# A change to a kernel

A Trainium2 kernel in Tile. Each change is traced through the code before it is run; then its result is given, and at the end why.

## The inputs

From the reference program:

~~~python
D_MODEL = 1024
BATCH = 1
SEQ = 512
DEPTH = 2
DEC_BATCH = 8
DEC_SEQ = 8
PAST_LEN = 256
PAGE_SIZE = 128
BRANCH_WIDTH = D_MODEL // 2
N_BRANCH = 3
S5_WIDTH = BRANCH_WIDTH
S5_GROUP = 16
S5_GROUPS = S5_WIDTH // S5_GROUP
S5_STATE = 64
FOX_HEAD_DIM = 64
FOX_HEADS = BRANCH_WIDTH // FOX_HEAD_DIM
FOX_WIDTH = FOX_HEADS * FOX_HEAD_DIM
Q_BLOCK = 128
SSD_WIDTH = BRANCH_WIDTH
SSD_HEAD_DIM = 64
SSD_HEADS = SSD_WIDTH // SSD_HEAD_DIM
SSD_GROUPS = 2
SSD_STATE = 128
SSD_CONV = 4
SSD_CHUNK = 128
SSD_CONV_DIM = SSD_WIDTH + 2 * SSD_GROUPS * SSD_STATE
D_IN = N_BRANCH * D_MODEL + S5_WIDTH + 3 * FOX_WIDTH + FOX_HEADS + SSD_WIDTH + SSD_CONV_DIM + SSD_HEADS
D_FF = ((8 * D_MODEL // 3 + 127) // 128) * 128
N_EXPERTS = 8
TOP_K = 2
D_FF_EXPERT = D_MODEL
N_DENSE = (DEPTH + 1) // 2
N_MOE = DEPTH // 2
ALPHA = (2 * DEPTH) ** 0.25
BETA = (8 * DEPTH) ** -0.25
LN_EPS = 1e-5
RMS_EPS = 1e-5
kernel_name = 'hybrid_s5_fox_ssd_decoder_step'
~~~

The reference program's inputs, by name, type and shape:

~~~text
x_prompt: float32 [1, 512, 1024]
x_sample: float32 [8, 8, 1024]
cache_k: float32 [2, 20, 128, 8, 64]
cache_v: float32 [2, 20, 128, 8, 64]
cache_logf: float32 [2, 20, 128, 8]
page_table: int32 [8, 2]
state_s5_re: float32 [2, 8, 32, 64]
state_s5_im: float32 [2, 8, 32, 64]
state_conv: float32 [2, 8, 3, 1024]
state_ssd: float32 [2, 8, 8, 64, 128]
w_in: float32 [2, 1024, 6672]
b_gate: float32 [2, 3, 1024]
b_fgate: float32 [2, 8]
s5_lam_re: float32 [2, 32, 64]
s5_lam_im: float32 [2, 32, 64]
s5_log_dt: float32 [2, 32]
s5_b_re: float32 [2, 32, 64, 16]
s5_b_im: float32 [2, 32, 64, 16]
s5_c_re: float32 [2, 32, 16, 64]
s5_c_im: float32 [2, 32, 16, 64]
s5_d: float32 [2, 512]
s5_w_glu: float32 [2, 512, 512]
s5_b_glu: float32 [2, 512]
ssd_conv_w: float32 [2, 4, 1024]
ssd_conv_b: float32 [2, 1024]
ssd_dt_bias: float32 [2, 8]
ssd_a_log: float32 [2, 8]
ssd_d: float32 [2, 8]
ssd_norm_w: float32 [2, 512]
w_branch_s5: float32 [2, 512, 1024]
w_branch_fox: float32 [2, 512, 1024]
w_branch_ssd: float32 [2, 512, 1024]
w_o: float32 [2, 1024, 1024]
ln1_g: float32 [2, 1024]
ln1_b: float32 [2, 1024]
ln2_g: float32 [2, 1024]
ln2_b: float32 [2, 1024]
ffn_w_gate: float32 [1, 1024, 2816]
ffn_w_up: float32 [1, 1024, 2816]
ffn_w_down: float32 [1, 2816, 1024]
moe_w_router: float32 [1, 1024, 8]
moe_b_router: float32 [1, 8]
moe_w_gate: float32 [1, 8, 1024, 1024]
moe_w_up: float32 [1, 8, 1024, 1024]
moe_w_down: float32 [1, 8, 1024, 1024]
~~~

## The kernel

This version passes the check below. Parts that the changes do not touch are left out, as marked.

~~~python
import math
from contextlib import ExitStack
import concourse.bass as bass
import concourse.tile as tile
from concourse import mybir
from concourse._compat import with_exitstack
F32 = mybir.dt.float32
F32R = mybir.dt.float32r
I32 = mybir.dt.int32
U32 = mybir.dt.uint32
AF = mybir.ActivationFunctionType
OP = mybir.AluOpType
AX = mybir.AxisListType
ET = mybir.EngineType
PSUM = bass.MemoryType.PSUM
DRAM = bass.MemoryType.DRAM
P = 128
D = 1024
NP_ = 512
NB, NS = 8, 8
T = NP_ + NB * NS
HF = T // 2
# ... lines 23 to 28 left out
NE, FE = 8, 1024
CAP = 192
FLAG, SLAG = 2, 1
@with_exitstack
def decoder_step(ctx, tc, A, O):
    nc = tc.nc
    act, dve, pool, pe, sp = nc.scalar, nc.vector, nc.gpsimd, nc.tensor, nc.sync
    consts = ctx.enter_context(tc.tile_pool(name="consts", bufs=1))
    wk = ctx.enter_context(tc.tile_pool(name="wk", bufs=2))
    ps = ctx.enter_context(tc.tile_pool(name="ps", bufs=1, space=PSUM))
    dr = ctx.enter_context(tc.tile_pool(name="dr", bufs=1, space=DRAM))
    xx = ctx.enter_context(ExitStack())
    xp_ = xx.enter_context(tc.tile_pool(name="xx", bufs=1))
    wp = xx.enter_context(tc.tile_pool(name="wp", bufs=2))
    ctx.enter_context(tc.manual_schedule(engines={ET.SP}))
    cur = {}
    def U(tag, shape, dt=F32, name="u"):
        return cur["pool"].tile(shape, dt, name=name, tag=tag, bufs=cur["bufs"][tag])
# ... lines 47 to 50 left out
    def phase(name, **bufs):
        st_ = ExitStack()
        cur["pool"] = st_.enter_context(tc.tile_pool(name=name, bufs=1, reuse_waits="tile"))
        cur["bufs"] = bufs
        return st_
    def W5(name="w"):
        return U("W", [P, 512], F32, name)
    def V5(name="v"):
        return wk.tile([P, 512], F32, name=name, tag="v5", bufs=4)
    def MM(n=HF, name="mm"):
        return ps.tile([P, 512], F32, name=name, tag="mm", bufs=2)
    def PX(name="px"):
        return ps.tile([P, 512], F32, name=name, tag="px", bufs=2)
    def PA(name="pa"):
        return ps.tile([P, 512], F32, name=name, tag="pa", bufs=1)
    def PF(name="pf"):
        return ps.tile([P, 512], F32, name=name, tag="pf", bufs=2)
    def P5(name="p5"):
        return ps.tile([P, 512], F32, name=name, tag="p5", bufs=1)
    def cp(out, in_):
        return act.activation(out, in_, AF.Copy)
    def mul(e, out, a, b):
        e.tensor_tensor(out, a, b, op=OP.mult)
    def add(e, out, a, b):
        e.tensor_tensor(out, a, b, op=OP.add)
    def sub(e, out, a, b):
        e.tensor_tensor(out, a, b, op=OP.subtract)
    def stt(out, a, s, b, op0, op1):
        dve.scalar_tensor_tensor(out, a, s, b, op0=op0, op1=op1)
    def split(hi, lo, src, scale=1.0):
# ... lines 81 to 87 left out
    def bc(ap, axis, n):
        u = ap.unsqueeze(axis)
        shp = list(u.shape)
        shp[axis] = n
        return u.to_broadcast(shp)
    def dexp(out, x, n):
        ki_ = wk.tile([P, 80], I32, name="eki", bufs=1)
        f = wk.tile([P, 3, 80], F32, name="ef", bufs=1)
# ... lines 96 to 107 left out
    pool.iota(jp, pattern=[[1, P]], base=0, channel_multiplier=-1)
# ... lines 109 to 115 left out
    ones = br[:, 0:P]
# ... lines 117 to 120 left out
    pool.iota(pidx, pattern=[[0, 1]], base=0, channel_multiplier=1)
# ... lines 122 to 126 left out
    pool.iota(lb, pattern=[[1, 8], [0, 8]], base=0, channel_multiplier=0)
# ... lines 128 to 140 left out
    pool.iota(e8, pattern=[[1, 8]], base=0, channel_multiplier=0)
# ... lines 142 to 144 left out
    tokid = consts.tile([P, 5], I32, name="tokid")
    pool.iota(tokid, pattern=[[P, 5]], base=0, channel_multiplier=1)
    dve.tensor_scalar(blkc, e8[:64], pb[:64], None, op0=OP.is_equal)
    qv = wk.tile([P, 512], I32, name="qv", tag="v5", bufs=4)[:64, 0:64]
    pool.iota(qv, pattern=[[8, 8], [1, 8]], base=0, channel_multiplier=-1)
# ... lines 150 to 154 left out
    eps = consts.tile([P, 2], F32, name="eps")
# ... lines 156 to 162 left out
    sp.dma_start(out=pgt, in_=pt_flat.unsqueeze(0).to_broadcast([P, 16]))
# ... lines 164 to 167 left out
        dve.tensor_tensor(t, t, pidx.to_broadcast([P, 16]), op=OP.add)
# ... lines 169 to 171 left out
    def tr(out, in_, n):
        pe.transpose(out, in_, ident[:n, :n])
    def load_x():
        xs = A["x_sample"].rearrange("b t d -> (b t) d")
        for i in range(5):
            n = P if i < 4 else 64
            src = A["x_prompt"][0, i * P:(i + 1) * P, :] if i < 4 else xs
            xt = U("A", [P, D], name="xt")
            sp.dma_start(out=xt[:n], in_=src)
            for k0 in (0, 4):
                pt = PX("xp")
                pv = pt.rearrange("p (k t) -> p k t", k=4)
# ... lines 184 to 187 left out
    WB = dict(pool=wp, wr=3, wh=4, wl=4)
    def wt_(shape, dt, tag):
        return WB["pool"].tile(shape, dt, name=tag, tag=tag, bufs=WB[tag])
    def wload(src, c0, ncol, kt):
        raw = wt_([P, 8, P], F32, "wr")
        sp.dma_start(out=raw[:, :kt, :ncol], in_=src[:, c0:c0 + ncol].rearrange("(k p) c -> p k c", p=P))
        return raw
    def wsplit(raw, ncol, kt):
        w = []
        for a in range(0, kt, 4):
            n = min(4, kt - a)
            hi = wt_([P, 4, P], F32R, "wh")
            lo = wt_([P, 4, P], F32R, "wl")
# ... lines 201 to 211 left out
    HS = (slice(0, HF), slice(HF, T))
    def colblocks(src, c0, ncol, kt, x, evac, by_half=False):
        for hs in (((0,), (1,)) if by_half else ((0, 1),)):
# ... lines 215 to 220 left out
    X = (xh, xl)
# ... lines 222 to 242 left out
    def s5_prep(l):
        e = dve
        lam = V5("lam")[:16, 0:256].rearrange("p (i n) -> p i n", i=2)
        for i, nm in enumerate(("s5_lam_re", "s5_lam_im")):
# ... lines 247 to 254 left out
        sp.dma_start(out=dl, in_=A["s5_d"][l].rearrange("(g c) -> g c", c=16))
        pt = P5()
# ... lines 257 to 266 left out
        lr, li, dt, th, mag, kf, r, rc, wv, sn, cs, ar, ai, nr, den, qr, qi, t1 = [sm[:, i] for i in range(18)]
# ... lines 268 to 285 left out
        for src, off, dst in ((r, 0.0, sn), (r, math.pi / 2, cs)):
# ... lines 287 to 322 left out
        for i, nm in enumerate(("s5_b_re", "s5_b_im")):
# ... lines 324 to 327 left out
        for i, nm in enumerate(("s5_c_re", "s5_c_im")):
# ... lines 329 to 331 left out
        pt = P5()
# ... lines 333 to 336 left out
        for i in range(2):
            t_ = V5("bbd").rearrange("p (g a c) -> p g a c", g=16, a=2)
# ... lines 339 to 342 left out
        for q in range(4):
# ... lines 344 to 347 left out
            t_ = t256[:, 0:4]
# ... lines 349 to 378 left out
            for a in range(2):
                g0 = a * 16 + q * 4
# ... lines 381 to 388 left out
    def s5_scan_and_out(l, us):
# ... lines 390 to 394 left out
        V = [UA([P, 16, 73], name=f"V{i}") for i in range(2)]
# ... lines 396 to 399 left out
        for i, nm in enumerate(("state_s5_re", "state_s5_im")):
# ... lines 401 to 409 left out
        for q in range(4):
            bm = UA([P, 4, 2, P], name="bmu")
            act.dma_start(out=bm, in_=BD[l][:, q * 4:q * 4 + 4])
            for i in range(2):
                pt = P5()
                pv = pt[:, :288].rearrange("p (g k) -> p g k", g=4)
# ... lines 416 to 449 left out
        for b in range(1, 8):
            C = [bc(V[i][:, :, 8 + b * 8], 2, 7) for i in range(2)]
# ... lines 452 to 485 left out
        for q in range(4):
# ... lines 487 to 489 left out
            for a in range(2):
# ... lines 491 to 493 left out
                pv = pt[:, :288].rearrange("p (g k) -> p g k", g=4)
# ... lines 495 to 537 left out
    class V2:
        def __init__(self, ts):
            self.ts = ts
# ... lines 541 to 546 left out
    prm = [consts.tile([P, 104], F32, name=f"prm{l}") for l in range(2)]
    tokp = [consts.tile([P, 32], F32, name=f"tokp{l}") for l in range(2)]
    R_BG, R_L1G, R_L1B, R_L2G, R_L2B, R_CW, R_CB, R_GLU, R_NW = 0, 24, 32, 40, 48, 56, 88, 96, 100
    def load_params(l):
        rows = V5("prow")[:104, 0:P]
        for nm, r0, n in (("b_gate", R_BG, 24), ("ln1_g", R_L1G, 8), ("ln1_b", R_L1B, 8), ("ln2_g", R_L2G, 8),
                          ("ln2_b", R_L2B, 8), ("ssd_conv_w", R_CW, 32), ("ssd_conv_b", R_CB, 8),
                          ("s5_b_glu", R_GLU, 4), ("ssd_norm_w", R_NW, 4)):
# ... lines 555 to 558 left out
        pt = PX()
# ... lines 560 to 565 left out
        for i, nm in enumerate(("b_fgate", "ssd_dt_bias", "ssd_a_log", "ssd_d")):
# ... lines 567 to 570 left out
    def mixer(l):
        w_in = A["w_in"][l]
        raw = wload_fd(w_in)
# ... lines 574 to 576 left out
        mm3(o, w, 8, X, HS, m=16)
        for h in range(2):
            cp(fd[:, HS[h]], o[h])
        pt = PX()
        pv = pt[:, :80].rearrange("p (i c) -> p i c", c=16)
# ... lines 582 to 613 left out
        pt = PX()
        for j0 in (0, 4):
# ... lines 616 to 629 left out
        colblocks(w_in, C_U, 512, 8, X, ev_u, by_half=(l == 1))
# ... lines 631 to 638 left out
    def dense(src, c0, kt, x, hs=(0, 1)):
# ... lines 640 to 643 left out
    def kqv(l, w_in):
# ... lines 645 to 653 left out
        for j in range(4):
            cs = slice(j * P, (j + 1) * P)
# ... lines 656 to 675 left out
    def fox(l):
# ... lines 677 to 682 left out
        pt = PF()
# ... lines 684 to 687 left out
        pt = PF()
# ... lines 689 to 694 left out
        def front(hp, h, i):
# ... lines 696 to 703 left out
            hs = slice((h % 2) * 64, (h % 2) * 64 + 64)
# ... lines 705 to 708 left out
            s_ = W5("s")
# ... lines 710 to 717 left out
        def back(hp, h, i, s_):
# ... lines 719 to 721 left out
            hs = slice((h % 2) * 64, (h % 2) * 64 + 64)
# ... lines 723 to 747 left out
    def fox_sample(l):
# ... lines 749 to 754 left out
        off = lambda i: bass.IndirectOffsetOnAxis(ap=pgi[l][:, i:i + 1], axis=0)
# ... lines 756 to 763 left out
        def front(bp):
# ... lines 765 to 770 left out
            for k in range(4):
                for h2 in range(2):
                    hs = slice(h2 * 64, h2 * 64 + 64)
# ... lines 774 to 778 left out
            sc = ptS[:, :320]
            for e in range(2):
                b = 2 * bp + e
                kpg = []
                for g in range(2):
                    t_ = SW("kpg")
# ... lines 785 to 787 left out
                for i in range(2):
# ... lines 789 to 793 left out
                    t_ = SW("kk")
# ... lines 795 to 797 left out
                for k in range(4):
                    pe.matmul(se[:, 0:256], lhsT=qb[:, k * P + e * 64:k * P + e * 64 + 64],
                              rhs=kk[k // 2][:, (k % 2) * 256:(k % 2) * 256 + 256], start=(k == 0), stop=False,
                              skip_group_check=True)
                pe.matmul(se[:, 0:128], lhsT=lx[:, 2 * e], rhs=strict, start=False, stop=False, skip_group_check=True)
                pe.matmul(se[:, 0:256], lhsT=lx[:, 2 * e + 1], rhs=br[:, 128:384], start=False, stop=False,
                          skip_group_check=True)
# ... lines 805 to 817 left out
            s_ = SW("ss")
# ... lines 819 to 822 left out
        def back(bp, r_):
            s_, vpg = r_
# ... lines 825 to 841 left out
            for h2 in range(2):
                hs = slice(h2 * 64, h2 * 64 + 64)
# ... lines 844 to 846 left out
    def conv(l, w_in):
        pr = prm[l]
# ... lines 849 to 851 left out
        def ev_x(j, h, o):
            if h == 0:
                xpt[j] = wk.tile([P, 603], F32, name="xp", tag="xp", bufs=4)
# ... lines 855 to 866 left out
            t_ = wk.tile([P, T], F32, name="cvt", tag="xp", bufs=4)
# ... lines 868 to 878 left out
        for j0 in (0, 4):
# ... lines 880 to 882 left out
            t_ = SW("cvo")
            cp(t_[:27], pt[:27])
            pool.dma_start(out=O[7][l, 0, :, j0 * P:j0 * P + 512], in_=t_[0:3])
            pool.dma_start(out=O[14][l].rearrange("b j c -> (b j) c")[:, j0 * P:j0 * P + 512], in_=t_[3:27])
    def ssd(l):
        lf = S["lf"]
        adt = wk.tile([P, 5, 8], F32, name="adt", bufs=1)
        mul(dve, adt, lf[:, :, 1, :], bc(tokp[l][:, 16:24], 1, 5))
        pt = PX()
        for i, m in enumerate((tri, strict, ones)):
# ... lines 893 to 895 left out
        pt = PX()
        for i, m in enumerate((tri_b, strict_b)):
# ... lines 898 to 900 left out
        hsrc = A["state_ssd"][l].rearrange("b (a h) p n -> a (h p) b n", h=2)
        h0s = [U("T", [P, 2, 8, P], name="h0s") for g in range(2)]
# ... lines 903 to 908 left out
        for i in range(5):
            n = P if i < 4 else 64
            ts = slice(i * P, i * P + n)
# ... lines 912 to 918 left out
            pt = PX()
            for j in range(4):
                tr(pt[:n, j * P:(j + 1) * P], XC(j), P)
            xd, xdd, bt, yt = SW("xd"), SW("xdd"), SW("bt"), SW("yt")
            mul(dve, v8(xd[:n]), v8(pt[:n]), bc(dt[:n, i], 2, 64))
            mul(dve, v8(yt[:n]), v8(pt[:n]), bc(tokp[l][:n, 24:32], 2, 64))
            mul(pool, v8(xdd[:n]), v8(xd[:n]), bc(es[:n], 2, 64))
            pt = PX()
            for g in range(2):
                tr(pt[:n, g * P:(g + 1) * P], XC(4 + g), P)
# ... lines 929 to 932 left out
            mul(dve, gm, pt[:n, 256:512].rearrange("p (g l) -> p g l", g=2)[:, :, :n], bc(mtri[:n, :n], 1, 2))
            yd = P5("yd")
            for g in range(2):
                ma = SW("ma")
                mav = ma[:n].rearrange("p (h s) -> p h s", h=4)[:, :, :n]
                mul(pool, mav, bc(mstr[:n, :n], 1, 4), bc(adt[:n, i, g * 4:g * 4 + 4], 2, n))
                pd = PX()
# ... lines 940 to 945 left out
                mul(dve, mtv, mtv, bc(gm[:, g], 1, 4))
# ... lines 947 to 950 left out
            if i:
# ... lines 952 to 959 left out
                mul(dve, v8(dx[:n]), v8(yo[:n]), bc(ea[:n], 2, 64))
                add(dve, yt[:n], yt[:n], dx[:n])
            pt = PX()
            ptv = pt.rearrange("p (j t) -> p j t", j=4)
            for j in range(4):
                tr(ptv[:, j, :n], yt[:n, j * P:(j + 1) * P], n)
# ... lines 966 to 968 left out
            if i < 4:
                pt = PX()
# ... lines 971 to 976 left out
                else:
                    mul(dve, v8(sn), v8(st), bc(ex[:, 2, i], 2, 64))
                    add(dve, sn, sn, pt)
                st = sn
            if i == 3:
                pt = PX()
                for j in range(4):
                    tr(pt[:, j * P:(j + 1) * P], st[:, j * P:(j + 1) * P], P)
                t_ = SW("sto")
                cp(t_, pt)
                pool.dma_start(out=O[8][l, 0].rearrange("(a h) p n -> (h p) a n", h=2),
# ... lines 988 to 994 stand in the diff
            t_ = wk.tile([P, HF], F32, name="zt_", tag="h288", bufs=4)
            act.activation(t_, o, AF.Tanh, scale=0.5)
            stt(t_, t_, 1.0, o, OP.add, OP.mult)
            y_ = y2[j // 2][:, j % 2, HS[h]]
            mul(dve, y_, y_, t_)
        colblocks(w_in, C_Z, 512, 8, X, ev_z)
        yh = [U("C", [P, 2, T], F32R, name=f"ysh{i}") for i in range(2)]
# ... lines 1002 to 1011 stand in the diff
            for j in range(4):
                y_ = y2[j // 2][:, j % 2, HS[h]]
                mul(dve, y_, y_, rs)
                nw = pr[:, R_NW + j:R_NW + j + 1]
                act.activation(yh[j // 2][:, j % 2, HS[h]], y_, AF.Copy, scale=nw)
                stt(yl[j // 2][:, j % 2, HS[h]], y_, nw, yh[j // 2][:, j % 2, HS[h]].bitcast(F32), OP.mult, OP.subtract)
        return YV(yh, yl)
    def ssd_sample(l, adt, XC, xdd, bt, yo, h0s):
        adx = SW("adx")
        pool.tensor_copy(adx[:64].rearrange("p (h d) -> p h d", h=8), bc(adt[:64, 4, :], 2, 64))
        pt = PX()
# ... lines 1023 to 1027 left out
        for g in range(2):
# ... lines 1029 to 1031 left out
            pool.tensor_copy(bass.AP(tensor=cm.tensor, offset=cm.offset, ap=[cm.ap[0], [72, 8], [1, 8]]),
                             XC(6 + g).rearrange("p (b t) -> p b t", b=8))
            bmks = []
            for bh in range(2):
                bmk = SW("bmk")
                mul(pool, bmk[:64].rearrange("p (b n) -> p b n", b=4), bc(bt[:64, g * P:(g + 1) * P], 1, 4),
                    bc(blkc[:, bh * 4:bh * 4 + 4], 2, P))
                bmks.append(bmk)
            for q in range(2):
                hp = 2 * g + q
                t_ = h0s[g][:, q]
                for b4 in range(2):
                    pt = PX()
                    for e in range(4):
                        tr(pt[:, e * P:(e + 1) * P], t_[:, 4 * b4 + e, :], P)
# ... lines 1047 to 1052 left out
                for bh in range(2):
                    pt = PX()
                    pe.matmul(pt, lhsT=xdd[:64, hp * P:(hp + 1) * P], rhs=bmks[bh][:64], start=True, stop=True)
                    hv = t_[:, bh * 4:bh * 4 + 4, :]
                    mul(dve, hv, hv, bc(eto[:, hp, bh * 4:bh * 4 + 4], 2, P))
                    add(dve, hv, hv, pt.rearrange("p (b n) -> p b n", b=4))
                act.dma_start(out=hdst[hp], in_=t_)
    def wload_fd(w_in):
        raw = wt_([P, 8, P], F32, "wr")
        for i, c in enumerate((C_FG, C_DT)):
            sp.dma_start(out=raw[:, :, i * 8:(i + 1) * 8], in_=w_in[:, c:c + 8].rearrange("(k p) c -> p k c", p=P))
        return raw
    def gated(l, br_, j, yv):
        w_in = A["w_in"][l]
        wb = A[("w_branch_s5", "w_branch_fox", "w_branch_ssd")[br_]][l]
        o = dense(w_in, br_ * 1024 + j * P, 8, X)
        t = []
        for h in range(2):
            t.append(wk.tile([P, HF], F32, name="gt", tag="h288", bufs=4))
            c0 = R_BG + br_ * 8 + j
            act.activation(t[h], o[h], AF.Tanh, scale=0.5, bias=prm[l][:, c0:c0 + 1])
        o = dense(wb, j * P, 4, yv)
        for h in range(2):
            stt(t[h], t[h], 1.0, o[h], OP.add, OP.mult)
        return t
    def merge5(l, yv):
        for j in range(8):
            t = gated(l, 0, j, yv)
            for h in range(2):
                act.dma_start(out=MD[l][j, :, HS[h]], in_=t[h])
    def merge(l, yf, ys, mhl):
        for j in range(8):
            m5 = wk.tile([P, T], F32, name="m5", tag="xp", bufs=4)
            pool.dma_start(out=m5, in_=MD[l][j])
            for br_, y in ((1, yf), (2, ys)):
                t = gated(l, br_, j, y)
                for h in range(2):
                    add(dve, m5[:, HS[h]], m5[:, HS[h]], t[h])
            for h in range(2):
                split(mhl[0][:, j, HS[h]], mhl[1][:, j, HS[h]], m5[:, HS[h]])
    def load_yf(l):
        yh, yl = [[U("C", [P, 2, T], F32R, name=f"yf{q}{i}") for i in range(2)] for q in "hl"]
        for j in range(4):
            t = wk.tile([P, T], F32, name="yft", tag="xp", bufs=4)
            pool.dma_start(out=t, in_=FD[l][j])
            split(yh[j // 2][:, j % 2], yl[j // 2][:, j % 2], t)
        return YV(yh, yl)
    def hilo(y):
        yh = [UA([P, 2, T], F32R, name=f"yh{i}") for i in range(2)]
        yl = [UA([P, 2, T], F32R, name=f"yl{i}") for i in range(2)]
        for i in range(2):
            for k in range(2):
                split(yh[i][:, k], yl[i][:, k], y[i][:, k])
        return YV(yh, yl)
    def xsum(h, j):
# ... lines 1108 to 1145 stand in the diff
        hq = {}
        def front(f, hs):
            wg = wsplit(wload(wg_, f * P, P, 8), P, 8)
            og = [MM()[:, :HF] for h in hs]
            mm3(og, wg, 8, X, [HS[h] for h in hs])
            wu = wsplit(wload(wu_, f * P, P, 8), P, 8)
            ou = [PF()[:, :HF] for h in hs]
            mm3(ou, wu, 8, X, [HS[h] for h in hs])
            if f not in hq:
                hq[f] = U("H", [P, 2, T], F32R, name="hq")
            for h, g_, u_ in zip(hs, og, ou):
                sg = wk.tile([P, HF], F32, name="sg", tag="h288", bufs=4)
                act.activation(sg, g_, AF.Silu)
                mul(dve, sg, sg, u_)
                split(hq[f][:, 0, HS[h]], hq[f][:, 1, HS[h]], sg)
        class HV:
            def __init__(self, p_, f0):
                self.p, self.f0 = p_, f0
            def __getitem__(self, key):
                p_, k, s_ = key
                return hq[self.f0 + k][p_, self.p, s_]
        r = None
        for c, (f0, f1) in enumerate(((0, 8), (8, 15), (15, NF))):
            lead = 3 if c == 0 else 0
            for h in range(2 if lead else 0):
                for f in range(lead):
                    front(f, (h,))
            for f in range(f0 + lead, f1):
                front(f, (0, 1))
            if r is None:
# ... lines 1176 to 1181 stand in the diff
                        b = min(a + 8, f1)
                        w = wsplit(wload(wd_[a * P:b * P], j * P, P, b - a), P, b - a)
                        mm3(o, w, b - a, (HV(0, a), HV(1, a)), [HS[h] for h in hs], st=(a == f0), sp_=(b == f1))
                    for h, o_ in zip(hs, o):
                        r_ = r[j // 2][:, j % 2, HS[h]]
                        if c == 0:
# ... lines 1188 to 1203 stand in the diff
        s5_prep(0)
# ... lines 1205 to 1241 stand in the diff
        ix = sc[:, 80:120].bitcast(U32).rearrange("p (a b) -> p a b", a=5)
        for i in range(5):
            dve.max(mx[:, i], L[:, i])
            dve.max_index(ix[:, i], mx[:, i], L[:, i])
        ef = sc[:, 120:130].rearrange("p (a b) -> p a b", a=2)
        dve.tensor_copy(ef, ix[:, :, 0:2].rearrange("p i c -> p c i"))
        oh = sc[:, 130:210].rearrange("p (a b c) -> p a b c", a=2, b=5)
        for c in range(2):
            dve.tensor_tensor(oh[:, c], bc(e8f, 1, 5), bc(ef[:, c], 2, 8), op=OP.is_equal)
            dve.memset(oh[64:, c, 4], 0.0)
        cnt = sc[:, 210:250].rearrange("p (a b) -> p a b", a=5)
        add(dve, cnt, oh[:, 0], oh[:, 1])
        ls = sc[:, 250:298].rearrange("p (a b) -> p a b", a=6)
        dve.memset(ls[:, 0], 0.0)
        for i in range(5):
            add(dve, ls[:, i + 1], ls[:, i], cnt[:, i])
        pt = PX()
        pe.matmul(pt[:, :40], lhsT=bef, rhs=cnt, start=True, stop=False)
        pe.matmul(pt[:, :40], lhsT=ones, rhs=ls[:, 0:5], start=False, stop=True)
        pe.matmul(pt[:, 64:72], lhsT=ones, rhs=ls[:, 5], start=True, stop=True)
        tmp = sc[:, 298:378].rearrange("p (a b c) -> p a b c", a=2, b=5)
        rp = sc[:, 378:388].rearrange("p (a b) -> p a b", a=2)
# ... lines 1264 to 1285 stand in the diff
        dexp(de, de, 5)
# ... lines 1287 to 1321 stand in the diff
            for q in range(2):
                tr(pv[:, q, 0:P], g0[:, (k + q) * P:(k + q + 1) * P], P)
                tr(pv[:, q, P:CAP], g1[:64, (k + q) * P:(k + q + 1) * P], 64)
            split(xe[:, k:k + 2, 0], xe[:, k:k + 2, 1], pv)
        def mm2(o, w, x):
            for k in range(8):
                h_, l_ = w[k // 4]
                xf = x[:, k].rearrange("p a t -> p (a t)")
                if k < 7:
                    pe.matmul(o, lhsT=h_[:, k % 4, :], rhs=xf, start=(k == 0), stop=False)
                pe.matmul(o[:, 0:CAP], lhsT=l_[:, k % 4, :], rhs=x[:, k, 0], start=False, stop=False,
                          skip_group_check=True)
            pe.matmul(o, lhsT=h_[:, 3, :], rhs=xf, start=False, stop=True)
        def both(o, name):
            t = wk.tile([P, CAP], F32, name=name, tag="h288", bufs=4)
            cp(t, o[:, CAP:2 * CAP])
            add(dve, t, t, o[:, 0:CAP])
            return t
        he = U("HE", [P, 8, 2, CAP], F32R, name="he")
        for f in range(8):
            wg = wsplit(wload(wg_, f * P, P, 8), P, 8)
            og = MM()[:, :2 * CAP]
            mm2(og, wg, xe)
            wu = wsplit(wload(wu_, f * P, P, 8), P, 8)
            ou = PF()[:, :2 * CAP]
            mm2(ou, wu, xe)
            g_ = both(og, "eg")
            act.activation(g_, g_, AF.Silu)
# ... lines 1350 to 1356 stand in the diff
            mm2(o, w, he)
            y_ = both(o, "ey")
            pt = PX()
            tr(pt[:, 0:P], y_[:, 0:P], P)
# ... lines 1361 to 1378 stand in the diff
                sp.dma_start(out=xt[:n], in_=X1D[i * P:i * P + n])
                for c in range(2):
                    gt = U("G", [P, D], name="cg")
                    pool.indirect_dma_start(out=gt[:n], out_offset=None, in_=YO,
# ... lines 1383 to 1404 stand in the diff
            ag = wk.tile([P, 4], F32, name="ag")
# ... lines 1406 to 1428 stand in the diff
        's5_b_im', 's5_c_re', 's5_c_im', 's5_d', 's5_w_glu', 's5_b_glu', 'ssd_conv_w', 'ssd_conv_b', 'ssd_dt_bias',
        'ssd_a_log', 'ssd_d', 'ssd_norm_w', 'w_branch_s5', 'w_branch_fox', 'w_branch_ssd', 'w_o', 'ln1_g', 'ln1_b',
        'ln2_g', 'ln2_b', 'ffn_w_gate', 'ffn_w_up', 'ffn_w_down', 'moe_w_router', 'moe_b_router', 'moe_w_gate',
        'moe_w_up', 'moe_w_down']
_OUTS = [(1, 512, 1024), (8, 8, 1024), (2, 1, 512, 8, 64), (2, 1, 512, 8, 64), (2, 1, 512, 8), (2, 1, 32, 64),
         (2, 1, 32, 64), (2, 1, 3, 1024), (2, 1, 8, 64, 128), (2, 8, 8, 8, 64), (2, 8, 8, 8, 64), (2, 8, 8, 8),
         (2, 8, 32, 64), (2, 8, 32, 64), (2, 8, 3, 1024), (2, 8, 8, 64, 128)]
def kernel(**inputs):
    import numpy as _np
    import concourse.bacc as _bacc
# ... lines 1439 to 1447 left out
    outs = [nc.dram_tensor(f"out_{i}_dram", s, F32, kind="ExternalOutput").ap() for i, s in enumerate(_OUTS)]
# ... lines 1449 to 1452 left out
~~~

## The check

Each version is built for the chip and then run in the instruction-level simulator with its race detector on. The run must end, and the outputs must be finite and agree with the reference within bounds. A version can fail by a data race, a semaphore race, a deadlock, NaN or inf, wrong values, a read of memory that it has not written, or a refusal by the build. The simulator fills memory that was never written with NaN and refuses most reads of bytes that still belong to an earlier tile. Tile gives a tile its slot at its first write; tiles of one tag take their slots in the order in which the code first writes them, while other ready work may be reordered; a deadlock over slots is found when the kernel is built. The race detector takes semaphore waits and drains, with what follows from them, as order. Queue order serves between TensorE's matmuls and transposes, except in the row-tile case below; on another engine it does not order a compute instruction's write after an earlier compute instruction's read, whatever the distance. It also counts as data races, when nothing orders them, two engines on one PSUM bank and 32-partition quadrant, reads included; two matmuls from different row tiles of one tiling mode into one bank and quadrant; and two Pool instructions in which different Q7 cores both read or both write the same 16 partitions, the cores being counted from each operand's start partition. A wait on an engine's compute instruction covers its earlier compute instructions. Most reads of SBUF or PSUM bytes last written under another tensor's name are refused, padding included.

## Change 1, to the kernel above

~~~diff
--- before.py
+++ after.py
@@ -988,7 +988,7 @@
                                in_=t_.rearrange("p (a n) -> p a n", a=4))
     def gate_z(l, w_in):
         pr = prm[l]
-        y2 = [U("Y", [P, 2, T], name=f"y2{i}") for i in range(2)]
+        y2 = [U("M", [P, 2, T], name=f"y2{i}") for i in range(2)]
         for j in range(4):
             pool.dma_start(out=y2[j // 2][:, j % 2], in_=YS[l][j])
         def ev_z(j, h, o):
@@ -1002,10 +1002,15 @@
         yl = [U("C", [P, 2, T], F32R, name=f"ysl{i}") for i in range(2)]
         for h in range(2):
             pt = PX()
+            s2 = U("L", [P, HF], F32, name="lns2")
             for j in range(4):
                 sq = wk.tile([P, HF], F32, name="sq", tag="h288", bufs=4)
                 act.activation(sq, y2[j // 2][:, j % 2, HS[h]], AF.Square)
-                pe.matmul(pt[:, :HF], lhsT=ones, rhs=sq, start=(j == 0), stop=(j == 3))
+                if j == 0:
+                    pool.tensor_copy(s2, sq)
+                else:
+                    add(pool, s2, s2, sq)
+            pe.matmul(pt[:, :HF], lhsT=ones, rhs=s2, start=True, stop=True)
             rs = wk.tile([P, HF], F32, name="rs", tag="h288", bufs=4)
             act.activation(rs, pt[:, :HF], AF.Sqrt, scale=0.25 / 512, bias=eps[:, 0:1])
             dve.reciprocal(rs, rs)
@@ -1108,38 +1113,77 @@
         t = wk.tile([P, HF], F32, name="xsum", tag="h288", bufs=4)
         add(pool, t, xh[:, j, HS[h]].bitcast(F32), xl[:, j, HS[h]].bitcast(F32))
         return t
-    def norm(r, h, pr, g0, b0, ecol, out):
-        R = lambda j: r[j // 2][:, j % 2, HS[h]]
-        pm = PX()
-        for j in range(8):
-            pe.matmul(pm[:, :HF], lhsT=ones, rhs=R(j), start=(j == 0), stop=(j == 7))
-        pv = PX()
-        for j in range(8):
-            stt(R(j), pm[:, :HF], -1.0 / 1024, R(j), OP.mult, OP.add)
-            sq = wk.tile([P, HF], F32, name="sq", tag="h288", bufs=4)
-            act.activation(sq, R(j), AF.Square)
-            pe.matmul(pv[:, :HF], lhsT=ones, rhs=sq, start=(j == 0), stop=(j == 7))
-        rs = wk.tile([P, HF], F32, name="rs", tag="h288", bufs=4)
-        act.activation(rs, pv[:, :HF], AF.Sqrt, scale=1.0 / 1024, bias=eps[:, ecol:ecol + 1])
-        dve.reciprocal(rs, rs)
-        for j in range(8):
-            mul(dve, R(j), R(j), rs)
-            act.activation(R(j), R(j), AF.Identity, scale=pr[:, g0 + j:g0 + j + 1], bias=pr[:, b0 + j:b0 + j + 1])
-            out(j, h, R(j))
+    def psum_(e, tiles, t):
+        e.tensor_tensor(t, tiles[0], tiles[1], op=OP.add)
+        for x in tiles[2:]:
+            e.tensor_tensor(t, t, x, op=OP.add)
+    class Norm:
+        def __init__(self, r, h):
+            self.R = lambda j: r[j // 2][:, j % 2, HS[h]]
+            self.h, self.j = h, 0
+            if h:
+                self.pm = PX()
+            else:
+                self.s = U("L", [P, HF], F32, name="lns")
+        def ready(self, j):
+            R = self.R
+            if self.h:
+                lo, self.j = self.j, (j - 1 if j < 7 else 8)
+                for k in range(lo, self.j):
+                    pe.matmul(self.pm[:, :HF], lhsT=ones, rhs=R(k), start=(k == 0), stop=(k == 7))
+            elif j == 1:
+                add(pool, self.s, R(0), R(1))
+            elif j > 1:
+                add(pool, self.s, self.s, R(j))
+        def finish(self, pr, g0, b0, ecol, out):
+            R, h = self.R, self.h
+            if h:
+                pm = self.pm
+            else:
+                pm = PX()
+                pe.matmul(pm[:, :HF], lhsT=ones, rhs=self.s, start=True, stop=True)
+                s2 = U("L", [P, HF], F32, name="lns2")
+            pv = PX()
+            for j in range(8):
+                stt(R(j), pm[:, :HF], -1.0 / 1024, R(j), OP.mult, OP.add)
+                sq = wk.tile([P, HF], F32, name="sq", tag="h288", bufs=4)
+                act.activation(sq, R(j), AF.Square)
+                if h:
+                    pe.matmul(pv[:, :HF], lhsT=ones, rhs=sq, start=(j == 0), stop=(j == 7))
+                elif j == 0:
+                    pool.tensor_copy(s2, sq)
+                else:
+                    add(pool, s2, s2, sq)
+            if not h:
+                pe.matmul(pv[:, :HF], lhsT=ones, rhs=s2, start=True, stop=True)
+            rs = wk.tile([P, HF], F32, name="rs", tag="h288", bufs=4)
+            act.activation(rs, pv[:, :HF], AF.Sqrt, scale=1.0 / 1024, bias=eps[:, ecol:ecol + 1])
+            dve.reciprocal(rs, rs)
+            for j in range(8):
+                mul(dve, R(j), R(j), rs)
+                g_, b_ = pr[:, g0 + j:g0 + j + 1], pr[:, b0 + j:b0 + j + 1]
+                if h and j % 2:
+                    dve.tensor_scalar(R(j), R(j), g_, b_, op0=OP.mult, op1=OP.add)
+                else:
+                    act.activation(R(j), R(j), AF.Identity, scale=g_, bias=b_)
+                out(j, h, R(j))
     def to_x(j, h, v):
         split(xh[:, j, HS[h]], xl[:, j, HS[h]], v)
-    def mixer_out(l, mhl, out):
+    def mixer_out(l, mhl, out, done):
         r = [U("C", [P, 2, T], name=f"r{i}") for i in range(4)]
         def ev(j, h, o):
             stt(r[j // 2][:, j % 2, HS[h]], xsum(h, j), 2 * ALPHA, o, OP.mult, OP.add)
         for h in range(2):
+            nrm = Norm(r, h)
             for j in range(8):
                 w = wsplit(wload(A["w_o"][l], j * P, P, 8), P, 8)
                 o = MM()[:, :HF]
                 mm3([o], w, 8, mhl, [HS[h]])
                 ev(j, h, o)
-            norm(r, h, prm[l], R_L1G, R_L1B, 1, out)
-        return r
+                nrm.ready(j)
+            nrm.finish(prm[l], R_L1G, R_L1B, 1, out)
+            if done:
+                done(r, h)
     def ffn():
         wg_, wu_, wd_ = A["ffn_w_gate"][0], A["ffn_w_up"][0], A["ffn_w_down"][0]
         NF = DFF // P
@@ -1176,6 +1220,7 @@
                 r = [U("R", [P, 2, T], name=f"rf{i}") for i in range(4)]
             last = f1 == NF
             for hs in (((0,), (1,)) if last else ((0, 1),)):
+                nrm = Norm(r, hs[0]) if last else None
                 for j in range(8):
                     o = [MM()[:, :HF] for h in hs]
                     for a in range(f0, f1, 8):
@@ -1188,16 +1233,18 @@
                             stt(r_, xsum(h, j), ALPHA, o_, OP.mult, OP.add)
                         else:
                             add(dve, r_, r_, o_)
+                    if last:
+                        nrm.ready(j)
                 if last:
-                    norm(r, hs[0], prm[0], R_L2G, R_L2B, 0, to_x)
+                    nrm.finish(prm[0], R_L2G, R_L2B, 0, to_x)
     MA = dict(A=7, K=4, S=12, T=2, W=8)
-    MB = dict(C=8, Y=2, M=8, W=3)
-    def mixer_end(l, out):
+    MB = dict(C=8, M=8, W=2, L=2, RW=1)
+    def mixer_end(l, out, done=None):
         yf = load_yf(l)
         ys = gate_z(l, A["w_in"][l])
         mhl = [V2([U("M", [P, 2, T], F32R, name=f"m{q}{i}") for i in range(4)]) for q in "hl"]
         merge(l, yf, ys, mhl)
-        return mixer_out(l, mhl, out)
+        mixer_out(l, mhl, out, done)
     load_params(0)
     with phase("mix0", **MA):
         load_x()
@@ -1205,37 +1252,62 @@
         mixer(0)
     with phase("mix0b", **MB):
         mixer_end(0, to_x)
-    with phase("ffn", A=5, H=10, R=4):
+    with phase("ffn", A=5, H=10, R=4, L=2):
         load_params(1)
         s5_prep(1)
         ffn()
     X1D = dr.tile([T, D], F32, name="X1D")
-    YB = dr.tile([NE * CAP, D], F32, name="YB")
+    X1C = dr.tile([T, D], F32, name="X1C")
+    YB = dr.tile([(NE - 1) * CAP, D], F32, name="YB")
+    YL = dr.tile([CAP, D], F32, name="YL")
     YO = dr.tile([NE * 2 * CAP, D], F32, name="YO")
     TL = dr.tile([NE * T, 1], I32, name="TL")
     M = {}
     def route_init():
-        z = wk.tile([P, 512], I32, name="tlz", tag="v5", bufs=4)[:, 0:36]
-        dve.memset(z, 0)
-        pool.dma_start(out=TL.rearrange("(p c) o -> p (c o)", p=P), in_=z)
+        M["wr"] = U("RW", [P, 8, 8], F32, name="rtw")
+        sp.dma_start(out=M["wr"], in_=A["moe_w_router"][0].rearrange("(k p) e -> p k e", p=P))
         brt = consts.tile([P, 8], F32, name="brt")
         sp.dma_start(out=brt, in_=A["moe_b_router"][0].unsqueeze(0).to_broadcast([P, 8]))
         M["brt"] = brt
+        M["rows"] = consts.tile([P, 3, 2, 5], I32, name="rrow")
+        M["wts"] = consts.tile([P, 4, 2, 5], F32, name="rwt")
+        M["tl"] = consts.tile([P, 2, 8], I32, name="rtl")
+        M["mci"] = consts.tile([P, 1], I32, name="rmci")
+        M["mrow"] = consts.tile([P, 5], I32, name="mrow")
+        M["mw"] = consts.tile([P, 5], F32, name="mw")
+    def route_half(r, h):
+        lg = wk.tile([P, T], F32, name="lg", tag="xp", bufs=4)
+        M["lg", h] = lg
+        o = MM()[:8, :HF]
+        for k in range(8):
+            pe.matmul(o, lhsT=M["wr"][:, k], rhs=r[k // 2][:, k % 2, HS[h]], start=(k == 0), stop=(k == 7))
+        cp(lg[:8, :HF], o)
+        if h:
+            route(r)
+        for i in ((0, 1), (2, 3, 4))[h]:
+            n = P if i < 4 else 64
+            t_ = U("C", [P, D], name="x1t")
+            for j0 in (0, 4):
+                pt = PF()
+                for j in range(4):
+                    k = j0 + j
+                    tr(pt[:n, j * P:(j + 1) * P], r[k // 2][:, k % 2, i * P:i * P + n], P)
+                cp(t_[:n, j0 * P:j0 * P + 512], pt[:n])
+            for d_ in (X1D, X1C):
+                act.dma_start(out=d_[i * P:i * P + n], in_=t_[:n])
     def route(r):
-        raw = wload(A["moe_w_router"][0], 0, 8, 8)
-        lg = wk.tile([P, T], F32, name="lg", tag="xp", bufs=4)
-        for h in range(2):
-            o = MM()[:8, :HF]
-            for k in range(8):
-                pe.matmul(o, lhsT=raw[:, k, :8], rhs=r[k // 2][:, k % 2, HS[h]], start=(k == 0), stop=(k == 7))
-            cp(lg[:8, HS[h]], o)
+        sc = U("C", [P, 432], name="rsc")
         pt = PX()
-        sc = W5("rsc")
         L = sc[:, 0:40].rearrange("p (a b) -> p a b", a=5)
         dve.memset(L, 0.0)
+        lg = wk.tile([P, T], F32, name="lga", tag="xp", bufs=4)
+        cp(lg[:8, 256:288], M["lg", 0][:8, 256:288])
+        cp(lg[:8, 288:384], M["lg", 1][:8, 0:96])
         for i in range(5):
             n = P if i < 4 else 64
-            tr(pt[:n, i * 8:(i + 1) * 8], lg[:8, i * P:i * P + n], 8)
+            src = M["lg", 0][:8, i * P:i * P + n] if i < 2 else lg[:8, 256:384] if i == 2 else \
+                M["lg", 1][:8, i * P - HF:i * P - HF + n]
+            tr(pt[:n, i * 8:(i + 1) * 8], src, 8)
         add(dve, L[:, 0:4], pt[:, 0:32].rearrange("p (i e) -> p i e", i=4), bc(M["brt"], 1, 4))
         add(dve, L[:64, 4], pt[:64, 32:40], M["brt"][:64])
         mx = sc[:, 40:80].rearrange("p (a b) -> p a b", a=5)
@@ -1264,22 +1336,38 @@
         for c in range(2):
             mul(dve, tmp[:, c], pt[:, :40].rearrange("p (i e) -> p i e", i=5), oh[:, c])
         dve.tensor_reduce(rp.rearrange("p c i -> p (c i)"), tmp.rearrange("p c i e -> p (c i) e"), axis=AX.X, op=OP.add)
-        rows = consts.tile([P, 3, 2, 5], I32, name="rrow")
-        wts = consts.tile([P, 3, 2, 5], F32, name="rwt")
+        oht = U("W", [P, 2, 5, 8], F32R, name="oht")
+        tokf = sc[:, 420:425]
+        dve.tensor_copy(tokf, tokid)
+        for c in range(2):
+            mul(dve, oht[:, c], oh[:, c], bc(tokf, 2, 8))
+        io = U("W", [P, CAP], F32, name="io")
+        pool.iota(io.bitcast(I32), pattern=[[1, CAP]], base=0, channel_multiplier=0)
+        pool.tensor_copy(io, io.bitcast(I32))
+        pl = PX()
+        n_ = 0
+        for c in range(2):
+            for i in range(5):
+                s_ = wk.tile([P, CAP], F32R, name="rsel", tag="h288", bufs=4)
+                (dve, dve)[i % 2].tensor_scalar(s_, io, rp[:, c, i:i + 1], None, op0=OP.is_equal)
+                pe.matmul(pl[:, 0:8], lhsT=s_[:, 0:P], rhs=oht[:, c, i], start=(n_ == 0), stop=False,
+                          skip_group_check=True)
+                pe.matmul(pl[:CAP - P, 8:16], lhsT=s_[:, P:CAP], rhs=oht[:, c, i], start=False, stop=(n_ == 9),
+                          skip_group_check=True)
+                n_ += 1
+        tl = M["tl"]
+        dve.tensor_copy(tl[:, 0], pl[:, 0:8])
+        dve.tensor_copy(tl[:CAP - P, 1], pl[:CAP - P, 8:16])
+        mc = sc[:, 425:426]
+        dve.tensor_reduce(mc, pt[:, 64:72], axis=AX.X, op=OP.max)
+        dve.tensor_copy(M["mci"], mc)
+        rows, wts = M["rows"], M["wts"]
         tq = sc[:, 400:410].rearrange("p (a b) -> p a b", a=2)
         stt(rows[:, 0], ef, float(T), rp, OP.mult, OP.add)
         dve.tensor_scalar(wts[:, 1], rp, float(CAP), None, op0=OP.is_lt)
         dve.tensor_scalar(wts[:, 2], rp, float(CAP), None, op0=OP.is_ge)
-        dve.tensor_scalar(tq, rp, CAP - 1.0, None, op0=OP.min)
-        stt(rows[:, 1], ef, float(CAP), tq, OP.mult, OP.add)
         dve.tensor_scalar(tq, rp, float(-CAP), 0.0, op0=OP.add, op1=OP.max)
         stt(rows[:, 2], ef, 2.0 * CAP, tq, OP.mult, OP.add)
-        row = rows[:, 0]
-        mc = consts.tile([P, 1], F32, name="rmc")
-        dve.tensor_reduce(mc, pt[:, 64:72], axis=AX.X, op=OP.max)
-        mci = consts.tile([P, 1], I32, name="rmci")
-        dve.tensor_copy(mci, mc)
-        M["maxcnt"] = mci
         wt = wts[:, 0]
         de = sc[:, 410:415]
         sub(dve, de, mx[:, :, 1], mx[:, :, 0])
@@ -1287,35 +1375,30 @@
         dve.tensor_scalar(wt[:, 0], de, 1.0, None, op0=OP.add)
         dve.reciprocal(wt[:, 0], wt[:, 0])
         mul(dve, wt[:, 1], de, wt[:, 0])
-        for q in (1, 2):
-            mul(dve, wts[:, q], wts[:, q], wt)
-        for c in range(2):
-            for i in range(5):
-                n = P if i < 4 else 64
-                pool.indirect_dma_start(out=TL, out_offset=bass.IndirectOffsetOnAxis(ap=row[:n, c, i:i + 1], axis=0),
-                                        in_=tokid[:n, i:i + 1], in_offset=None)
-        for i in range(5):
-            n = P if i < 4 else 64
-            for j0 in (0, 4):
-                pt = PX()
-                for j in range(4):
-                    k = j0 + j
-                    tr(pt[:n, j * P:(j + 1) * P], r[k // 2][:, k % 2, i * P:i * P + n], P)
-                t_ = W5("x1t")
-                cp(t_[:n], pt[:n])
-                pool.dma_start(out=X1D[i * P:i * P + n, j0 * P:j0 * P + 512], in_=t_[:n])
-        tl = consts.tile([P, 2, 8], I32, name="rtl")
-        tlv = TL.rearrange("(e s) o -> s (e o)", e=NE)
-        pool.dma_start(out=tl[:, 0], in_=tlv[0:P])
-        pool.dma_start(out=tl[:64, 1], in_=tlv[P:CAP])
-        M.update(rows=rows, wts=wts, tl=tl)
-    def expert(e, c, tl0, tl1, dst, r0):
-        wg_, wu_, wd_ = A["moe_w_gate"][0, e], A["moe_w_up"][0, e], A["moe_w_down"][0, e]
-        xe = U("XE", [P, 8, 2, CAP], F32R, name="xe")
+        mul(dve, wts[:, 2], wts[:, 2], wt)
+        mul(dve, wt, wts[:, 1], wt)
+        dve.tensor_scalar(wts[:, 3], ef, NE - 1.0, None, op0=OP.is_equal)
+        mul(dve, wts[:, 3], wts[:, 3], wts[:, 1])
+        sub(dve, wts[:, 1], wts[:, 1], wts[:, 3])
+        mul(dve, tq, rp, wts[:, 3])
+        add(dve, tq[:, 0], tq[:, 0], tq[:, 1])
+        dve.tensor_copy(M["mrow"], tq[:, 0])
+        stt(tq, ef, float(CAP), rp, OP.mult, OP.add)
+        mul(dve, tq, tq, wts[:, 1])
+        dve.tensor_copy(rows[:, 1], tq)
+        mul(dve, wts[:, 1], wts[:, 1], wt)
+        mul(dve, wts[:, 3], wts[:, 3], wt)
+        add(dve, M["mw"], wts[:, 3, 0], wts[:, 3, 1])
+    def gather(tl0, tl1):
         g0, g1 = U("G", [P, D], name="g0"), U("G", [P, D], name="g1")
         pool.indirect_dma_start(out=g0, out_offset=None, in_=X1D, in_offset=bass.IndirectOffsetOnAxis(ap=tl0, axis=0))
         pool.indirect_dma_start(out=g1[:64], out_offset=None, in_=X1D,
                                 in_offset=bass.IndirectOffsetOnAxis(ap=tl1, axis=0))
+        return g0, g1
+    def expert(e, g, dst, r0):
+        wg_, wu_, wd_ = A["moe_w_gate"][0, e], A["moe_w_up"][0, e], A["moe_w_down"][0, e]
+        xe = U("XE", [P, 8, 2, CAP], F32R, name="xe")
+        g0, g1 = g
         for k in range(0, 8, 2):
             pt = PX()
             pv = pt[:, :2 * CAP].rearrange("p (k t) -> p k t", k=2)
@@ -1350,7 +1433,7 @@
             u_ = both(ou, "eu")
             mul(dve, g_, g_, u_)
             split(he[:, f, 0], he[:, f, 1], g_)
-        y0, y1 = U("G", [P, D], name="y0"), U("G", [P, D], name="y1")
+        y0, y1 = U("YT", [P, D], name="y0"), U("YT", [P, D], name="y1")
         for j in range(8):
             w = wsplit(wload(wd_, j * P, P, 8), P, 8)
             o = MM()[:, :2 * CAP]
@@ -1361,18 +1444,26 @@
             tr(pt[:64, P:2 * P], y_[:, P:CAP], P)
             cp(y0[:, j * P:(j + 1) * P], pt[:, 0:P])
             dve.tensor_copy(y1[:64, j * P:(j + 1) * P], pt[:64, P:2 * P])
-        pool.dma_start(out=dst[bass.ds(r0, P)], in_=y0)
-        pool.dma_start(out=dst[bass.ds(r0 + P, CAP - P)], in_=y1[:64])
+        act.dma_start(out=dst[bass.ds(r0, P)], in_=y0)
+        act.dma_start(out=dst[bass.ds(r0 + P, CAP - P)], in_=y1[:64])
     def overflow():
-        cnt = nc.values_load(M["maxcnt"][0:1, 0:1], min_val=0, max_val=T)
+        cnt = nc.values_load(M["mci"][0:1, 0:1], min_val=0, max_val=T)
         with tc.If(cnt > CAP):
+            z = U("G", [P, D], name="tlz")[:, 0:36].bitcast(I32)
+            dve.memset(z, 0)
+            pool.dma_start(out=TL.rearrange("(p c) o -> p (c o)", p=P), in_=z)
+            for c in range(2):
+                for i in range(5):
+                    n = P if i < 4 else 64
+                    off = bass.IndirectOffsetOnAxis(ap=M["rows"][:n, 0, c, i:i + 1], axis=0)
+                    pool.indirect_dma_start(out=TL, out_offset=off, in_=tokid[:n, i:i + 1], in_offset=None)
             with tc.For_i(0, NE) as e:
                 for c in range(2):
                     ti = wk.tile([P, 2], I32, name="ti", bufs=1)
                     r0 = e * T + (c + 1) * CAP
                     pool.dma_start(out=ti[:, 0:1], in_=TL[bass.ds(r0, P)])
                     pool.dma_start(out=ti[:64, 1:2], in_=TL[bass.ds(r0 + P, CAP - P)])
-                    expert(e, c + 1, ti[:, 0:1], ti[:64, 1:2], YO, e * (2 * CAP) + c * CAP)
+                    expert(e, gather(ti[:, 0:1], ti[:64, 1:2]), YO, e * (2 * CAP) + c * CAP)
             for i in range(5):
                 n = P if i < 4 else 64
                 xt = U("G", [P, D], name="cx")
@@ -1383,22 +1474,31 @@
                                             in_offset=bass.IndirectOffsetOnAxis(ap=M["rows"][:n, 2, c, i:i + 1], axis=0))
                     act.activation(gt[:n], gt[:n], AF.Copy, scale=M["wts"][:n, 2, c, i:i + 1])
                     stt(xt[:n], gt[:n], 1.0 / ALPHA, xt[:n], OP.mult, OP.add)
-                sp.dma_start(out=X1D[i * P:i * P + n], in_=xt[:n])
-    def combine():
-        gb = [U("G", [P, D], name=f"lnb{i}") for i in range(2)]
-        for i, nm in enumerate(("ln2_g", "ln2_b")):
-            sp.dma_start(out=gb[i], in_=A[nm][1].unsqueeze(0).to_broadcast([P, D]))
-        row, wt = M["rows"][:, 1], M["wts"][:, 1]
+                sp.dma_start(out=X1C[i * P:i * P + n], in_=xt[:n])
+    def combine_start():
+        rows, wts = M["rows"], M["wts"]
         for i in range(5):
             n = P if i < 4 else 64
-            xt = U("G", [P, D], name="cx")
-            sp.dma_start(out=xt[:n], in_=X1D[i * P:i * P + n])
+            M["cx", i] = xt = U("CX", [P, D], name="cx")
+            act.dma_start(out=xt[:n], in_=X1C[i * P:i * P + n])
             act.activation(xt[:n], xt[:n], AF.Copy, scale=ALPHA)
             for c in range(2):
                 gt = U("G", [P, D], name="cg")
                 pool.indirect_dma_start(out=gt[:n], out_offset=None, in_=YB,
-                                        in_offset=bass.IndirectOffsetOnAxis(ap=row[:n, c, i:i + 1], axis=0))
-                stt(xt[:n], gt[:n], wt[:n, c, i:i + 1], xt[:n], OP.mult, OP.add)
+                                        in_offset=bass.IndirectOffsetOnAxis(ap=rows[:n, 1, c, i:i + 1], axis=0))
+                act.activation(gt[:n], gt[:n], AF.Copy, scale=wts[:n, 1, c, i:i + 1])
+                add(pool, xt[:n], xt[:n], gt[:n])
+    def combine():
+        lb_ = U("XE", [P, 2, D], name="lnb")
+        for i, nm in enumerate(("ln2_g", "ln2_b")):
+            act.dma_start(out=lb_[:, i], in_=A[nm][1].unsqueeze(0).to_broadcast([P, D]))
+        for i in range(5):
+            n = P if i < 4 else 64
+            xt = M["cx", i]
+            gt = U("G", [P, D], name="cg")
+            pool.indirect_dma_start(out=gt[:n], out_offset=None, in_=YL,
+                                    in_offset=bass.IndirectOffsetOnAxis(ap=M["mrow"][:n, i:i + 1], axis=0))
+            stt(xt[:n], gt[:n], M["mw"][:n, i:i + 1], xt[:n], OP.mult, OP.add)
             bs = wk.tile([P, 2, 6], F32, name="bs")
             for c in range(2):
                 dve.bn_stats(bs[:n, c], xt[:n, c * 512:(c + 1) * 512])
@@ -1406,23 +1506,33 @@
             dve.bn_aggr(ag[:n, 0:2], bs[:n])
             act.activation(ag[:n, 2:3], ag[:n, 1:2], AF.Sqrt, bias=eps[:n, 0:1])
             dve.reciprocal(ag[:n, 2:3], ag[:n, 2:3])
-            dve.tensor_scalar(xt[:n], xt[:n], ag[:n, 0:1], ag[:n, 2:3], op0=OP.subtract, op1=OP.mult)
-            mul(dve, xt[:n], xt[:n], gb[0][:n])
-            add(dve, xt[:n], xt[:n], gb[1][:n])
+            stt(ag[:n, 3:4], ag[:n, 0:1], -1.0, ag[:n, 2:3], OP.mult, OP.mult)
+            act.activation(xt[:n], xt[:n], AF.Identity, scale=ag[:n, 2:3], bias=ag[:n, 3:4])
+            for c in range(2):
+                cs = slice(c * 512, c * 512 + 512)
+                mul((dve, pool)[c], xt[:n, cs], xt[:n, cs], lb_[:n, 0, cs])
+                add((dve, pool)[c], xt[:n, cs], xt[:n, cs], lb_[:n, 1, cs])
             o = O[0][0, i * P:(i + 1) * P] if i < 4 else O[1].rearrange("b t d -> (b t) d")
             sp.dma_start(out=o, in_=xt[:n])
-    route_init()
     with phase("mix1", **MA):
         mixer(1)
     with phase("mix1b", **MB):
-        r = mixer_end(1, lambda j, h, v: None)
-        route(r)
+        route_init()
+        mixer_end(1, lambda j, h, v: None, route_half)
     xx.close()
-    with phase("moe", XE=2, HE=2, G=8):
-        WB.update(pool=cur["pool"], wr=5, wh=10, wl=10)
+    mw = ctx.enter_context(tc.tile_pool(name="moew", bufs=1))
+    WB.update(pool=mw, wr=5, wh=10, wl=10)
+    with phase("moe", XE=2, HE=2, G=4, YT=2, CX=5):
+        tls = lambda e: (M["tl"][:, 0, e:e + 1], M["tl"][:64, 1, e:e + 1])
+        nxt = gather(*tls(0))
+        overflow()
         for e in range(NE):
-            expert(e, 0, M["tl"][:, 0, e:e + 1], M["tl"][:64, 1, e:e + 1], YB, e * CAP)
-        overflow()
+            g = nxt
+            if e < NE - 1:
+                nxt = gather(*tls(e + 1))
+            else:
+                combine_start()
+            expert(e, g, *((YB, e * CAP) if e < NE - 1 else (YL, 0)))
         combine()
 _INS = ['x_prompt', 'x_sample', 'cache_k', 'cache_v', 'cache_logf', 'page_table', 'state_s5_re', 'state_s5_im',
         'state_conv', 'state_ssd', 'w_in', 'b_gate', 'b_fgate', 's5_lam_re', 's5_lam_im', 's5_log_dt', 's5_b_re',
~~~

### Trace

1. Hunks in order.
- gate_z: `y2` moves from tag Y to tag M. The RMS sum goes through a Pool-summed `s2` (tag L) and one matmul.
- `norm` becomes class `Norm`: h=0 uses L tiles `s`, `s2`; h=1 holds a px tile `pm` over the j loop.
- mixer_out and ffn call `ready`/`finish`; mixer_out gains `done`.
- MB becomes C=8, M=8, W=2, L=2, RW=1; ffn gains L=2.
- DRAM: new X1C and YL; YB shrinks to 7·192 rows.
- route_init loads `wr` (RW) and creates the consts tiles.
- route_half: logits per half (xp tag), `x1t` (tag C) stored to X1D and X1C.
- route: `rsc` on tag C; `tl` built by one-hot matmuls into px tile `pl`; `mrow`, `mw` are new.
- gather is split out of expert; `y0`, `y1` move to tag YT; their stores move to the act queue.
- overflow zeroes and scatters TL inside the If, and writes X1C.
- combine splits into combine_start (CX, YB) and combine (YL, XE).
- The moe phase has G=4, YT=2, CX=5, a new pool `moew`, and prefetched gathers.

2. Tag M, 8 slots. `y2` takes two and is last read in gate_z by the `yh`/`yl` writes. The eight `mhl` tiles are first written in merge, so the last two wait on releases that need nothing from merge. No cycle.

3. Tag L, 2 slots. gate_z takes one `s2` per h, released by its matmul. Norm h=0 takes `s` and then `s2`, at most two. At j=0 `pool.tensor_copy(s2, sq)` writes before any read, and `ready(1)` writes `s` from R(0), R(1). All operands are SBUF, 128 partitions from 0, legal for Pool.

4. `ready` for h=1. j=0 gives lo=0, self.j=-1 and an empty range. j=1 gives lo=-1, self.j=0, so `range(-1, 0)` runs k=-1. That matmul has `start=False` and reads `r[-1 // 2][:, -1 % 2, HS[1]]`, which is `r[3][:, 1, 288:576]`, that is R(7) of half 1. j=2 gives `range(0, 1)`, k=0 with `start=True`; j=3..6 give k=1..4; j=7 gives k=5,6,7. Does the stray sum survive? The Trainium skill (PSUM — Partial Sum Buffer) states that a first matmul clears the written bits of the bank and overwrites, and that matmuls complete in program order, so k=0 discards it. The read itself remains.

5. Who wrote R(7) of half 1 before the k=-1 read? In mixer_out, `r = [U("C", [P, 2, T], ...)]` are fresh tiles. Half 0 writes only `r[j // 2][:, j % 2, HS[0]]`, columns 0:288, through `ev` and `finish`. Half 1 at j=1 has written R(0) and R(1), both in `r[0]`. `r[3][:, 1, 288:576]` is first written by `ev(7, 1, o)`, six trips later. Tile sees the read before that write in trace order and orders the write after it. Tag C has 8 slots, and `yf` (4 tiles) plus gate_z's `yh`, `yl` (4 tiles) filled all of them earlier in the phase. So `r3` sits in a slot last written under `yf..` or `ysh`/`ysl`, whose `[P, 2, T]` extent covers these columns through `split(yh[j // 2][:, j % 2], ...)` and the HS[h] writes. The matmul reads bytes that still belong to an earlier tile, in mix0b, layer 0, on every schedule.

6. The same stray read in ffn. There chunk c=0 wrote both halves of every `rf` tile, so k=-1 reads written data and k=0 overwrites the sum. As a read it is harmless in ffn. In mix1b it repeats the fault of step 5.

7. Does the builder object to a matmul without start on a fresh `pm`? The passing code passes `skip_group_check=True` for irregular groups, so a group check exists, and this matmul lacks that flag. When that check fires, the Trainium skill does not say. This is noted as an alternative only.

8. Tag px, 2 slots, in Norm. h=1: `pm` is first written at j=1, `pv` in finish; the j loop uses MM tiles only. h=0: `pm`, then `pv`. In route: `pt` (logits), `pt` (counts), `pl`. The logits tile is released after the adds into L, so `pl` and the counts tile coexist. Two slots suffice.

9. Tag C in mix1b. `r` holds four; `x1t` and `rsc` rotate through the other four, which merge has released. `x1t` at `[P, 1024]` fp32 is 4096 B, below the 4608 B slot. For h=0, i=0,1 read columns 0:256, inside the normalised half 0. No cycle over these slots.

10. Tag xp, 4 slots. `lg` h=0, `lg` h=1 and `lga` are live together, three of four. `lga[:8, 256:384]` is fully written by the two copies. For i=3 the source is columns 96:224 of half 1, and for i=4 224:288, inside the written `:HF`.

11. The `pl` group. The first matmul starts on 128 partitions and clears all four quadrants of the bank. The first write to columns 8:16 finds clear bits and overwrites; later ones add. Padding rows have `oh[64:, c, 4]` zeroed, so `oht` is zero there. Empty slots give token 0, a valid row of X1D. Whether a DVE write of float32r and token ids up to 575 stay exact, the Trainium skill does not say. W=2 holds `oht` and `io`.

12. Row indices. `wts[:, 1]` excludes expert 7, so `rows[:, 1]` is at most 6·192+191=1343, below 1344. Masked entries read row 0 with weight 0; YB row 0 is written by expert 0. `mrow` is below 192 and YL is fully written by expert 7.

13. Tag G, 4 slots. Two gathers of e and two of e+1 fill four; those of e+1 wait on the transposes of e−1 only. At e=7, `g` holds two and combine_start's `cg` tiles use the other two, released by Pool adds. Inside the If, `nxt` holds two, and the combine part needs `cx` plus one `cg` at a time. If the slots rotate strictly, a tile inside the If would wait on `nxt`, read only after the If; whether allocation takes any free slot there is a build matter not decided by the printed lines.

14. Space in moe, per partition: XE 24 KiB, HE 24, G 16, YT 8, CX 20, `moew` 20+20+20 = 152 KiB. The earlier layout had 48+32+60 = 140. wk and consts sizes are partly left out, so the total cannot be formed.

15. Weighing. The k=-1 matmul of steps 4 and 5 is certain and arrives in layer 0's mixer_out, before any routing code runs. A build refusal from space (step 14) or G slots around the If (step 13) would come earlier but is only possible. The expected first failure is the refused read of `r[3][:, 1, 288:576]` while it still holds an earlier C tile's data.

Verdict before the run: it reads memory that it has not written, or goes out of bounds (chance of passing: 4 in 100).

### Result

The version deadlocked.

~~~text
DeadlockException: Deadlock detected!
Tile tlz_22706 (needed by I-22705, BassTileConditionalBlock from kernel.py::1451) is waiting for a slot of tag 'G' of pool 'moe' (bufs=4); only 2 of that tag's slots are held (by g0_22683, g1_22684), but this control-flow block can't start until as many are free as its body uses.
If the tiles on a line above must be live at the same time, raise bufs= for their tag or give some of them another tag.
  line 1559, in kernel: with _tile.TileContext(nc, schedule_with_timeline_sim=True) as tc:
~~~

## Trying a fix

The build stops at the If of `overflow()`: its first G tile, `tlz`, gets no slot. Of G's 4 slots, `nxt = gather(*tls(0))` holds two, `g0` and `g1`, until `expert(0, ...)` transposes them, and that call comes after the If. The message says that the block starts only once as many slots are free as its body uses. The body's `tlz`, two gathers per loop trip, `cx` and `cg` use more than the two left, so block and gather wait on each other. The change set this off by placing the first gather before `overflow()`. No G tile may be live across the If; gathering afterwards costs no space, and later prefetches stay. The same patch clamps the bound in `ready`, whose k=-1 read of unwritten R(7) steps 4 and 5 found.

~~~diff
--- before.py
+++ after.py
@@ -1129,5 +1129,5 @@
             R = self.R
             if self.h:
-                lo, self.j = self.j, (j - 1 if j < 7 else 8)
+                lo, self.j = self.j, (max(j - 1, 0) if j < 7 else 8)
                 for k in range(lo, self.j):
                     pe.matmul(self.pm[:, :HF], lhsT=ones, rhs=R(k), start=(k == 0), stop=(k == 7))
@@ -1525,6 +1525,6 @@
     with phase("moe", XE=2, HE=2, G=4, YT=2, CX=5):
         tls = lambda e: (M["tl"][:, 0, e:e + 1], M["tl"][:64, 1, e:e + 1])
+        overflow()
         nxt = gather(*tls(0))
-        overflow()
         for e in range(NE):
             g = nxt
~~~

With the swap, all 4 G slots are free when the If starts, and no XE, HE or YT tile is live there. With the clamp, trips 0 and 1 issue nothing, trips 2 to 6 issue k=0 to 4, and trip 7 issues 5, 6 and 7, each after its write. No tile is added. Faults that the build stop hid, such as the `pl` group's flags or float32r exactness, remain the risk. Chance of passing: 66 in 100.

The patched version passed the check.

The build's slot deadlock is gone and the check passes; the version was not run on a chip. The swap cures the fault for the check and gives up expert 0's gather ahead of the If. "No G tile may be live" is too strong: tag CX, idle until `combine_start`, for the body's tiles is an alternative. What waits is the release of `g0` and `g1`, not the gather. The clamp was not tested alone.

## Why change 1 failed

What decides is that a `tc.If` is scheduled as one unit and needs its body's slots of a tag free at entry, as the message states; a tile written before the block cannot give its slot back in time where its last read has to come after the block, as here, where the transposes of `expert(0, ...)` write px tiles, a tag that the body uses too. In the kernel before the change G had 8 slots and `overflow()` followed the expert loop, so no G tile still had a reader ahead.

On a chip. The build stops while the instructions are being ordered, so no program exists and nothing reaches a chip.

The trace in hindsight. Step 13 reached the place and left it open. It counted only the least set of live tiles in the combine part ("needs `cx` plus one `cg` at a time"), skipped `tlz` and the body's gathers, and pictured the danger as strict rotation instead of a demand at entry. The printed order of `nxt` and `overflow()` and the cut of G were enough to raise the question.

Step 15 ranked it as "only possible" and put a simulator fault ahead of a build fault that it had not closed. The index arithmetic of step 4 holds. The patched version clamps that index, and no run reached the read of step 5 without the clamp, so its refusal stays unconfirmed.

The space that step 14 left open and the group check that step 7 noted did not stop the patched version. It keeps the moe layout and the `pl` group of step 11, but no longer issues the matmul of step 7.

To carry over. When a change moves a `tc.If`, adds tiles to its body, cuts the `bufs` of a tag that the body uses or prefetches a tile across it, list the tiles of each tag that are written before the block and read after it, and compare bufs minus those holders with the slots of that tag that the body uses, which the block needs free at entry. Settle such a build-time slot question before ranking any fault that only the simulator would meet.
